# A change to a kernel

A Trainium2 kernel in raw Bass. Each change is traced through the code before it is run; then its result is given, and at the end why.

## The inputs

From the reference program:

~~~python
D_MODEL = 1024
BATCH = 1
SEQ = 256
DEPTH = 2
SC_WIDTH = D_MODEL // 2
SC_KERNEL = 3
MLA_HEADS = 8
MLA_NOPE = 64
MLA_ROPE = 32
MLA_V = 64
MLA_Q_RANK = 384
MLA_KV_RANK = 256
ROPE_BASE = 10000.0
Q_BLOCK = 128
IN_COLS = 3 * SC_WIDTH + MLA_Q_RANK + MLA_KV_RANK + MLA_ROPE
MIX_WIDTH = SC_WIDTH + MLA_HEADS * MLA_V
CONF_KERNEL = 31
CONF_WIDTH = D_MODEL
D_FF = 4 * D_MODEL
N_EVEN = (DEPTH + 1) // 2
N_ODD = DEPTH // 2
EPS = 1e-6
DEPTH_2 = 1
HEAD_DIM = 64
ROPE_THETA = 10000.0
NORM_EPS = 1e-6
NEG_INF = -1e30
DIFF_HEADS = 4
DIFF_V_DIM = 2 * HEAD_DIM
DIFF_WIDTH = DIFF_HEADS * DIFF_V_DIM
NSA_HEADS = 8
NSA_KV_GROUPS = 2
NSA_HEADS_PER_GROUP = NSA_HEADS // NSA_KV_GROUPS
NSA_WIDTH = NSA_HEADS * HEAD_DIM
KV_COLS = NSA_KV_GROUPS * HEAD_DIM
CMP_BLOCK = 32
CMP_STRIDE = 16
CMP_HIDDEN = 4 * HEAD_DIM
SLC_BLOCK = 64
SLC_TOPK = 16
WINDOW = 512
NSA_Q_BLOCK = 64
N_BRANCHES = 3
MIX_WIDTH_2 = DIFF_WIDTH + NSA_WIDTH
_drawn_inputs = setup_inputs
def setup_inputs(seed=0):
    out = dict(first_inputs(seed))
    for name, value in second_inputs(seed + 1).items():
        if name != "x":
            out[name + "_2"] = value
    return out
def setup_inputs(seed=0):
    import zlib
    import numpy as np
    out = dict(_drawn_inputs(seed))
    spreads = {}
    factors = {'even_q_norm': 8.0,
     'even_kv_norm': 7.534,
     'odd_b_pw1': 3.904,
     'odd_ln_b': 4.138,
     'lambda_q1_2': 200.0,
     'lambda_q2_2': 8.0,
     'lambda_k2_2': 8.0,
     'diff_subln_2': 3.244,
     'k_cmp_pos_2': 64.0,
     'v_cmp_pos_2': 4.585,
     'ffn_post_norm_2': 3.014,
     'lambda_k1_2': 8.0,
     'k_cmp_w1_2': 5.223,
     'k_cmp_w2_2': 5.025}
    for name, (base, spread) in spreads.items():
        noise = np.random.default_rng([zlib.crc32(name.encode()), seed]).standard_normal(out[name].shape)
        drawn = base * np.exp(spread * noise) if base else spread * noise
        out[name] = jnp.asarray(drawn.astype(out[name].dtype))
    for name, factor in factors.items():
        out[name] = (out[name] * factor).astype(out[name].dtype)
    return out
~~~

## The kernel

This version passes the check below. Parts that the changes do not touch are left out, as marked.

~~~python
from contextlib import ExitStack
import numpy as np
import concourse.bass as bass
from concourse import mybir
F32 = mybir.dt.float32
F32R = mybir.dt.float32r
BF16 = mybir.dt.bfloat16
I32 = mybir.dt.int32
ALU = mybir.AluOpType
ACT = mybir.ActivationFunctionType
AX = mybir.AxisListType.X
ds = bass.ds
P = 128
T = 256
M = T // P
D = 1024
# ... lines 17 to 21 left out
NOPE, VD, NH = 64, 64, 8
# ... lines 23 to 33 left out
DH = 4
# ... lines 35 to 42 left out
C_CNEG, C_CONE = 512, 544
C_BLK, C_FREQ = 576, 584
C_WIN = 600
C_END = 632
# ... lines 47 to 86 left out
        at = tokens[i] - (first - CONV_PAD)
        inside = (at >= 0) & (at < FFT)
        c[:, C_FWD + i * P:C_FWD + (i + 1) * P] = np.where(inside[:, None], wave(is_sin, at), 0.0)
        at = tokens[i] - first
# ... lines 91 to 116 left out
    def link(self, ins):
        self.count += 1
        ins.then_inc(self.sem, 1)
        self.eng.wait_ge(self.sem, self.count if self.turn is None else self.turn * self.per + self.count)
    def enter(self, turn, per):
        self.turn, self.per, self.at = turn, per, self.count
# ... lines 123 to 126 left out
def two_blocks(nc, a, out):
    with ExitStack() as ctx:
# ... lines 129 to 131 left out
        def S(name):
            if name not in sems:
                sems[name] = ctx.enter_context(nc.semaphore(name))
            return sems[name]
# ... lines 136 to 142 left out
        gain = [sb(f"gain{i}", [P, D]) for i in range(4)]
        cst = sb("cst", [P, C_END])
        col = sb("col", [P, 1, P])
        bc = sb("bc", [P, 1024])
        st = sb("st", [P, 192])
        arena = sb("arena", [P, 10752])
        ident = cst[:, C_ID:C_ID + P]
        causal = cst[:, C_CAUSAL:C_CAUSAL + P]
        def AR(at, *dims, p=P, p0=0):
            n = int(np.prod(dims))
            v = arena[p0:p0 + p, at:at + n]
            if len(dims) == 2:
                return v.rearrange("p (a b) -> p a b", a=dims[0])
            if len(dims) == 3:
                return v.rearrange("p (a b c) -> p a b c", a=dims[0], b=dims[1])
            if len(dims) == 4:
                return v.rearrange("p (a b c d) -> p a b c d", a=dims[0], b=dims[1], c=dims[2])
            return v
# ... lines 161 to 186 left out
        bias_rest = hl2[:, 2:4, :].rearrange("p a n -> p (a n)")
        bias_pw2, bias_dw = bias_rest[:, 0:512], bias_rest[:, 512:1024]
        sel = hl2[:, 4, 0:2 * P].rearrange("p (i t) -> p i t", i=2)
        zb = AR(0, 8, T)
        eb = AR(7152, 8, T)
# ... lines 192 to 198 stand in the diff
        dqkT = AR(3072, 8, T)
        nqT = AR(5120, 4, T)
        kT2 = AR(6144, 2, 2, T)
        dv = AR(8192, M, 512)
        vsw = AR(9216, M, 2, 128)
        od = AR(9728, 8, P)
# ... lines 205 to 208 left out
        pcm = nrm[:, 1, 768:1024].rearrange("p (m h n) -> p m h n", m=2, h=8)
        pc = nrm[:, 0, 0:256].rearrange("p (a h m n) -> p a h m n", a=2, h=4, m=2)
# ... lines 211 to 218 left out
        gates = sb("gates", [P, M, 24])
# ... lines 220 to 232 left out
        both_gains = (gain[0][:, :], AR(8200, D))
# ... lines 234 to 239 left out
        mhalf = st[:, 4:12]
# ... lines 241 to 243 left out
        ss8, rs8 = st[:, 48:56], st[:, 56:64]
# ... lines 245 to 253 left out
        crs = st[:, 128:144]
# ... lines 255 to 344 left out
        with nc.Block() as block:
            @block.sync
            def _(sp):
                def load(n):
                    k, w, srcs = piece[n]
                    if n >= back(n):
                        sp.wait_ge(S("w_split"), n - back(n) + 1)
                    dst = pv(raw, n)
                    for i, src in enumerate(srcs):
                        part = w // len(srcs)
                        sp.dma_start(dst[:, :, i * part:(i + 1) * part], src).then_inc(S(f"landed{slot_of(n)}"), 16)
                def load_gain(s, src):
                    if s >= 4:
                        sp.wait_ge(S("gain_used"), max(s, 6) - 3)
                    sp.dma_start(gain[s % 4][:, :], src.partition_broadcast(P)).then_inc(S(f"gain{s % 4}"), 16)
                gains = [a["sandwich_gains"][i, j, :] for i in range(2) for j in range(4)] + [
                    a["attn_pre_norm_2"][0, :], a["attn_post_norm_2"][0, :],
                    a["ffn_pre_norm_2"][0, :], a["ffn_post_norm_2"][0, :]]
                for m in range(M):
                    sp.dma_start(x[:, m, :], a["x"][0, m * P:(m + 1) * P, :]).then_inc(S(f"x_in{m}"), 16)
# ... lines 365 to 370 left out
                def small(dst, src, sem="small"):
                    sp.dma_start(dst, src).then_inc(S(sem), 16)
# ... lines 373 to 399 left out
                def load_in_loop(n, i, per, src, cols=None):
                    slot = n % RING if per == 4 else (n - FIRST["ffn"]) % FF_RING
                    sp.wait_ge(S("w_split"), i * per + (n - (RING if per == 4 else FF_RING) + 1))
# ... lines 403 to 405 left out
                    sp.dma_start(dst, src).then_inc(S(f"landed{slot}"), 16)
                def load_conv():
# ... lines 408 to 414 left out
                    sp.wait_ge(S("bias_zero"), 1)
# ... lines 416 to 421 left out
                def load_mlp(layer, n0):
# ... lines 423 to 429 left out
                    with sp.Fori(1, MLP_BLOCKS) as i:
                        up(n0 + 2 - 4, i, i)
                        down(n0 + 4 - 4, i - 1, i)
                    if layer == 0:
                        load_gain(4, gains[4])
# ... lines 435 to 437 left out
                load_gain(5, gains[5])
                load_gain(6, gains[6])
                for n in range(FIRST["pw1"], FIRST["mlp1"]):
                    load(n)
                load_gain(7, gains[7])
                load_gain(8, gains[8])
                load_mlp(1, FIRST["mlp1"])
                load_gain(9, gains[9])
# ... lines 446 to 452 stand in the diff
                        for g, w in enumerate((w_gate, w_up)):
                            load_in_loop(n + h, turn, 3, w[:, 4 * h:4 * h + 4, ds(i * 256, 256)], (256 * g, 256 * g + 256))
                gate_up(f0, 0, 0)
# ... lines 456 to 461 stand in the diff
                             w_down[:, 2 * FF_BLOCKS - 2:2 * FF_BLOCKS, :]).then_inc(S(f"landed{slot_of(n)}"), 16)
                for m in range(M):
                    for h in range(2):
                        sp.wait_ge(S("x_new"), 4 * 5 + 2 * m + h + 1)
                        sp.dma_start(out[0, m * P:(m + 1) * P, 512 * h:512 * h + 512], x[:, m, 512 * h:512 * h + 512])\
                            .then_inc(S("stored"), 16)
                sp.wait_ge(S("stored"), 16 * 2 * M)
            @block.gpsimd
            def _(gp):
                me = Steps(gp, S("pool_step"))
                cursor = [0]
                def hi(n):
                    gp.wait_ge(S(f"landed{slot_of(n)}"), landed_at(n))
                    if n >= back(n):
                        gp.wait_ge(S("pe_piece"), n - back(n) + 1)
                    w = width_of(n)
                    gp.tensor_scalar(w_hi[slot_of(n)][:, 0:w], raw[slot_of(n)][:, 0:w], 1.0, 0.0,
                                     ALU.mult, ALU.add).then_inc(S("w_hi"), 1)
                def hi_until(n):
                    while cursor[0] <= min(n, N_PIECES - 1):
                        hi(cursor[0])
                        cursor[0] += 1
                def hi_in_loop(n, turn, per):
                    each = landed_at(n + per) - landed_at(n)
                    gp.wait_ge(S(f"landed{slot_of(n)}"), turn * each + landed_at(n))
                    gp.wait_ge(S("pe_piece"), turn * per + (n - back(n) + 1))
                    gp.sem_inc(S("pool_turn"), 1)
                    gp.tensor_scalar(w_hi[slot_of(n)][:, :], raw[slot_of(n)][:, :], 1.0, 0.0,
                                     ALU.mult, ALU.add).then_inc(S("w_hi"), 1)
                def hi_half(n, j):
                    gp.wait_ge(S(f"landed{n}" if j else f"front_landed{n}"), 16)
                    c = slice(1024 * j, 1024 * j + 1024)
                    ins = gp.tensor_scalar(w_hi[n][:, c], raw[n][:, c], 1.0, 0.0, ALU.mult, ALU.add)
# ... lines 495 to 498 left out
                me.link(gp.memset(mhalf, -0.5))
                squares = [0]
                def row_rsqrt(dst, sums, m, eps=EPS):
# ... lines 502 to 504 left out
                    me.link(gp.tensor_scalar(h, h, sums[:, 2 * m + 1:2 * m + 2], eps, ALU.add, ALU.add))
                    gp.tensor_tensor(dst[:, m:m + 1], h, mhalf[:, 0:1], ALU.pow).then_inc(S("rstd"), 1)
# ... lines 507 to 514 left out
                def gains_product(at, g):
                    for q in (g, g + 1):
                        gp.wait_ge(S(f"gain{q % 4}"), 16 * (q // 4 + 1))
# ... lines 518 to 545 left out
                def first_rsqrt(m):
# ... lines 547 to 549 left out
                    gp.tensor_tensor(rs_pre[:, m:m + 1], h, mhalf[:, 0:1], ALU.pow).then_inc(S("rstd"), 1)
# ... lines 551 to 556 left out
                means = ssx.rearrange("p (m h) -> p m h", m=M)[:, :, 0].unsqueeze(1).to_broadcast([P, 2, M])
                me.link(gp.tensor_scalar(eps4.rearrange("p (a m) -> p a m", a=2), means, EPS, None, ALU.mult))
# ... lines 559 to 561 left out
                me.link(gp.tensor_tensor(ss4, ss4, eps4, ALU.add))
                gp.tensor_tensor(rs4, ss4, mhalf[:, 0:4], ALU.pow).then_inc(S("lat_rstd"), 1)
                gp.wait_ge(S("first_rows"), 1)
                for i, (gate, row) in enumerate(((gate_b, first_row), (gate_c, first_row_2))):
                    gp.wait_ge(S("wide_read"), 2 * i + 2)
                    factor = row.rearrange("p m t -> p (m t)").unsqueeze(1).to_broadcast([P, 4, T])
# ... lines 568 to 587 left out
                for m in range(M):
                    gp.wait_ge(S("ln_stats"), m + 1)
                    me.link(gp.tensor_scalar(ss[:, m:m + 1], mv[:, m, 1:2], EPS, None, ALU.add))
                    gp.tensor_tensor(rstd[:, m:m + 1], ss[:, m:m + 1], mhalf[:, 0:1], ALU.pow)\
                        .then_inc(S("ln_rstd"), 1)
                gp.wait_ge(S("silu"), len(Z_GROUPS))
# ... lines 594 to 602 stand in the diff
                boundary(5, f0 - 1)
                with gp.Fori(0, FF_BLOCKS - 2) as i:
                    for j in range(3):
                        q = f0 + 3 + j
                        base = landed_at(q)
                        each = 32 if (q - f0 - 2) % 3 < 2 else 16
                        gp.wait_ge(S(f"landed{slot_of(q)}"), i * each + base)
                        gp.wait_ge(S("pe_piece"), i * 3 + (q - FF_RING + 1))
                        gp.sem_inc(S("pool_turn"), 1)
                        gp.tensor_scalar(w_hi[slot_of(q)][:, :], raw[slot_of(q)][:, :], 1.0, 0.0,
                                         ALU.mult, ALU.add).then_inc(S("w_hi"), 1)
                cursor[0] = f0 + 3 * (FF_BLOCKS - 1)
# ... lines 615 to 618 left out
            def _(dve):
                me = Steps(dve, S("dve_step"))
                link = me.link
                tt, stt, tsc = dve.tensor_tensor, dve.scalar_tensor_tensor, dve.tensor_scalar
                cursor = [0]
                def lo(n, turn=0, per=0):
                    w = width_of(n)
                    dve.wait_ge(S("w_hi"), turn * per + n + 1)
                    tt(w_lo[slot_of(n)][:, 0:w], raw[slot_of(n)][:, 0:w],
                       w_hi[slot_of(n)][:, 0:w].bitcast(F32), ALU.subtract).then_inc(S("w_split"), 1)
                def lo_until(n):
                    while cursor[0] <= min(n, N_PIECES - 1):
                        lo(cursor[0])
                        cursor[0] += 1
                def lo_half(n, half):
# ... lines 634 to 637 left out
                    ins = tt(w_lo[slot_of(n)][:, c], raw[slot_of(n)][:, c], w_hi[slot_of(n)][:, c].bitcast(F32),
# ... lines 639 to 644 left out
                def piece_done(n, turn=0, per=0):
                    dve.wait_ge(S("pe_piece"), turn * per + n + 1)
                def act_lo(src, k0, n, count, scale=1.0):
                    dve.wait_ge(S("act_hi"), count)
                    dst, high = act_hl[:, k0:k0 + n, T:2 * T], act_hl[:, k0:k0 + n, 0:T].bitcast(F32)
                    if scale == 1.0:
                        tt(dst, src, high, ALU.subtract).then_inc(S("act_lo"), 1)
# ... lines 652 to 661 left out
                def post_gain(m, h=None):
                    if m == 0:
                        g = norms[0]
                        dve.wait_ge(S("tile_out"), outs[0] + 1)
                        dve.wait_ge(S(f"gain{g % 4}"), 16 * (g // 4 + 1))
# ... lines 667 to 673 left out
                def pre_tile_1(g):
                    dve.wait_ge(S(f"gain{g % 4}"), 16 * (g // 4 + 1))
                    stt(pre_1, x[:, 1, :], rs_pre[:, 1:2], gain[g % 4][:, :], ALU.mult, ALU.mult).then_inc(S("pre_1"), 1)
# ... lines 677 to 695 left out
                def pre_tile(m, g):
                    next_rstd()
                    ssqs[0] += 4 if g else 2
                    if m == 0:
                        dve.wait_ge(S(f"gain{g % 4}"), 16 * (g // 4 + 1))
# ... lines 701 to 703 left out
                def post_add_pre(s, m, g):
                    next_rstd()
                    ssqs[0] += 4
                    if m == 0:
                        dve.wait_ge(S(f"gain{g % 4}"), 16 * (g // 4 + 1))
# ... lines 709 to 823 left out
                for i, quarter in enumerate((0.25, 0.0)):
# ... lines 825 to 832 left out
                    tsc(red, red, -3.1415925, None, ALU.max).then_inc(S("angles"), 1)
# ... lines 834 to 852 left out
                for m in range(M):
                    stt(lat[:, m, 0:QR], ps[:, ACC + 2 * m, 0:QR], rs4[:, m:m + 1], bc[:, 0:QR], ALU.mult, ALU.mult)
                    stt(lat[:, m, QR:QR + KVR], ps[:, ACC + 2 * m + 1, 0:KVR], rs4[:, 2 + m:3 + m],
                        bc[:, QR:QR + KVR], ALU.mult, ALU.mult).then_inc(S("lat_normed"), 1)
# ... lines 857 to 894 left out
                def head_max(h):
# ... lines 896 to 899 left out
                    dve.tensor_reduce(nmx[b][:, 0:2], ps[:, b, :].rearrange("p (m t) -> p m t", m=2), AX, ALU.max,
                                      negate=True).then_inc(S("row_max"), 1)
# ... lines 902 to 918 left out
                tt(gate_b, gate_b, gate_c, ALU.mult).then_inc(S("ya"), 1)
# ... lines 920 to 1029 left out
                tsc(ln_shift, mv[:, 1, 0:1], rstd[:, 1:2], -1.0, ALU.mult, ALU.mult).then_inc(S("ln_shift"), 1)
                layer_norm(0, 512, D).then_inc(S("normed"), 1)
                def z_odd(k):
                    dve.wait_ge(S("z_turned"), k + 1)
                    tsc(zb[:, k, :], z_bank(k), vcol("ln_g", k), vcol("ln_b", k), ALU.mult, ALU.add)\
                        .then_inc(S("z_odd"), 1)
                def silu(g):
                    k0, kn = Z_GROUPS[g]
                    dve.wait_ge(S("z_tanh"), g + 1)
                    stt(zb[:, k0:k0 + kn, :], eb[:, k0:k0 + kn, :], 1.0, zb[:, k0:k0 + kn, :], ALU.add, ALU.mult)\
# ... lines 1040 to 1060 left out
                lo_until(FIRST["pw2"] + 3)
                boundary_later(3, FIRST["mlp1"] - 1)
                mlp(FIRST["mlp1"], 1)
                def tab(c, m, *shape):
                    v = cst[:, c + 64 * m:c + 64 * m + 64]
                    for _ in shape:
                        v = v.unsqueeze(1)
                    return v.to_broadcast([P, *shape, 64])
                n = FIRST["w_in_2"]
                lo_until(n + 6)
                piece_done(n + 3)
                kd = tok2.rearrange("p (m a g u d) -> p m a g u d", m=2, a=4, g=2, u=2)
                for m in range(M):
                    src = tall_out(ACC, m, 768).rearrange("p (a v g d) -> p a v g d", a=3, v=2, g=2)[:, :, 0]
                    ta, tb = (t[:, 0:384].rearrange("p (a g d) -> p a g d", a=3, g=2) for t in (t1, t2))
                    link(rope(kd[:, m, 0:3, :, 0, :], src, tab(C_COS, m, 3, 2), tab(C_SIN, m, 3, 2), ta, tb, HD // 2))
                    link(tt(kd[:, m, 0:3, :, 1, :], ta, tb, ALU.add))
# ... lines 1078 to 1084 stand in the diff
                    ins = tt(kcv_of(par, 1), turned_windows(par), kcv_of(par, 0).bitcast(F32), ALU.subtract)
                tt(kcv[:, :, 1, 256:272], pos_cols, kcv[:, :, 0, 256:272].bitcast(F32), ALU.subtract)\
                    .then_inc(S("kcv_lo"), 1)
                def rope_heads(src, m, heads, dst):
                    src = src.rearrange("p (h d) -> p h d", d=HD)
                    ta, tb = (t[:, 0:heads * HD].rearrange("p (h d) -> p h d", d=HD) for t in (t1, t2))
                    link(rope(dst, src, tab(C_COS, m, heads), tab(C_SIN, m, heads), ta, tb, HD // 2))
                lo_until(n + 10)
# ... lines 1093 to 1098 left out
                lo_until(n + 13)
                def rope_queries_2(m):
                    piece_done(n + 11)
                    src = ps[:, ACC + 2 + m, :].rearrange("p (a b d) -> p a b d", a=4, b=2)
                    ta, tb = (t[:, 0:512].rearrange("p (a b d) -> p a b d", a=4, b=2) for t in (t1, t2))
                    link(rope(nqt[m][:, :, 0:2, :], src, tab(C_COS, m, 4, 2), tab(C_SIN, m, 4, 2), ta, tb, HD // 2))
                    link(tt(nqt[m][:, :, 2, :], ta[:, :, 0, :], tb[:, :, 0, :], ALU.add))
                    dve.sem_inc(S("nq_roped"), 1)
                def compressed_hidden():
                    dve.wait_ge(S("hid_tanh"), 1)
                    link(stt(hid_kv, hid_th, 1.0, ps[:, ACC + 1, 0:120], ALU.add, ALU.mult))
                    for c in range(2):
                        ins = dve.tensor_copy(
                            hidrep[:, c].rearrange("p (g r) n -> p g r n", g=2)[:, :, :, 0:15],
                            hidv[:, c, :].rearrange("p (g n) -> p g n", g=2).unsqueeze(2).to_broadcast([P, 2, 4, 15]))
                    ins.then_inc(S("hidc"), 1)
                HEADS = DH + NH
                pcv = nrm[:, 0, 0:256].rearrange("p (r n) -> p r n", n=16)[:, :, 0:15]
                def row_max(u):
                    b, bank = u % 2, score_bank(u)
                    dve.wait_ge(S("att_scores"), u + 1)
                    if u >= 2:
                        dve.wait_ge(S("att_exp"), u - 1)
                    dve.tensor_reduce(nmx[b][:, 0:2], ps[:, bank:bank + 2, 0:128], AX, ALU.max, negate=True)
                    dve.tensor_reduce(nmx[b][:, 2:4], ps[:, bank:bank + 2, 128:384], AX, ALU.max, negate=True)\
                        .then_inc(S("att_max"), 1)
                def weigh(u):
                    b = u % 2
                    dve.wait_ge(S("att_exp"), u + 1)
                    if 4 <= u < DH + 4:
                        dve.wait_ge(S("od"), u - 3)
                    link(dve.reciprocal(rinv[u % 4], rsum[b]))
                    if u < DH:
                        link(stt(cf[b][:, 0:2], rsum[b].rearrange("p (m a) -> p m a", m=2)[:, :, 0], lamn[:, :],
                                 rinv[u % 4].rearrange("p (m a) -> p m a", m=2)[:, :, 1], ALU.mult, ALU.mult))
                        for m, c in enumerate((slice(0, 128), slice(128, 384))):
                            ins = stt(p2[b][:, 0, c], p2[b][:, 1, c], cf[b][:, m:m + 1], p2[b][:, 0, c],
                                      ALU.mult, ALU.add)
                    else:
                        h = u - DH
                        gt = gates[:, :, 3 * h + 1:3 * h + 3]
                        link(tt(cf[b].rearrange("p (m a) -> p m a", m=2), rinv[u % 4].rearrange("p (m a) -> p m a", m=2),
                                gt, ALU.mult))
                        for m, c in enumerate((slice(0, 128), slice(128, 384))):
                            for a_ in range(2):
                                ins = tsc(p2[b][:, a_, c], p2[b][:, a_, c], cf[b][:, 2 * m + a_:2 * m + a_ + 1], None,
                                          ALU.mult)
                    ins.then_inc(S("att_probs"), 1)
                def compressed_kv():
                    dve.wait_ge(S("cmp_kv"), 1)
                    tsc(kcT, ps[:, ACC + 1, 128:158], 0.5, None, ALU.mult).then_inc(S("kcT"), 1)
                    stt(vsel, ps[:, ACC + 1, 192:256].unsqueeze(1).to_broadcast([P, 8, 64]), 0.5,
                        cst[:, C_BLK:C_BLK + 8].unsqueeze(2).to_broadcast([P, 8, 64]), ALU.mult, ALU.mult)\
                        .then_inc(S("vsel"), 1)
                def compressed_shift():
                    dve.wait_ge(S("cscores"), 1)
                    neg = cst[:, C_CNEG:C_CNEG + 32].rearrange("p (m n) -> p m n", m=2)[:, :, 0:15]
                    for par in range(2):
                        ins = tt(pc[:, par, :, :, 0:15],
                                 ps[:, UP + par, 0:128].rearrange("p (h m n) -> p h m n", h=4, m=2)[:, :, :, 0:15],
                                 neg.unsqueeze(1).to_broadcast([P, 4, 2, 15]), ALU.add)
                    ins.then_inc(S("cscores_read"), 1)
                    dve.wait_ge(S("cscores_read"), 1)
                    link(dve.tensor_reduce(cmx, pcv, AX, ALU.max))
                    tt(pcv, pcv, cmx.unsqueeze(2).to_broadcast([P, 16, 15]), ALU.subtract).then_inc(S("cshift"), 1)
# ... lines 1164 to 1194 stand in the diff
                row_max(DH + 1)
                weigh(DH)
                compressed_shift()
                row_max(DH + 2)
                weigh(DH + 1)
                row_max(DH + 3)
                compressed_weigh()
# ... lines 1202 to 1221 stand in the diff
                pair_low_2(3)
                boundary(5, FIRST["ffn"] - 1)
                f0 = FIRST["ffn"]
                def silu_gate(i):
                    for j in range(2):
                        dve.wait_ge(S("ff_half"), 2 * i + j + 1)
                        dst = (gsum, usum)[j]
                        tt(dst, ps[:, UP + 2 * j:UP + 2 * j + 2, 0:T], htmp[:, 2 * j:2 * j + 2, :], ALU.add)\
                            .then_inc(S("ff_sum"), 1)
                    dve.wait_ge(S("ff_tanh"), i + 1)
                    link(stt(gsum, esum, 1.0, gsum, ALU.add, ALU.mult))
                    tt(hb[:, 0:2, :], gsum, usum, ALU.mult).then_inc(S("ff_hidden"), 1)
# ... lines 1234 to 1237 left out
                lo_until(f0 + 2)
                silu_gate(0)
                lo_until(f0 + 3)
                ff_lo(0)
                with dve.Fori(0, FF_BLOCKS - 2) as i:
                    me.enter(i, 1)
                    lo(f0 + 4, i, 3)
                    lo(f0 + 5, i, 3)
                    silu_gate(i + 1)
                    lo(f0 + 6, i, 3)
                    ff_lo(i + 1)
                me.leave(FF_BLOCKS - 2)
                cursor[0] = f0 + 4 + 3 * (FF_BLOCKS - 2)
                lo_until(N_PIECES - 1)
# ... lines 1252 to 1260 left out
            def _(act):
                me = Steps(act, S("act_step"))
                link = me.link
# ... lines 1264 to 1271 left out
                def piece_done(n, turn=0, per=0):
                    act.wait_ge(S("pe_piece"), turn * per + n + 1)
# ... lines 1274 to 1276 left out
                def hi(n):
                    act.wait_ge(S(f"landed{slot_of(n)}"), landed_at(n))
                    act.wait_ge(S("pe_piece"), n - back(n) + 1)
                    act.wait_ge(S("w_hi"), n)
                    w = width_of(n)
                    f(w_hi[slot_of(n)][:, 0:w], raw[slot_of(n)][:, 0:w], ACT.Copy).then_inc(S("w_hi"), 1)
# ... lines 1283 to 1416 left out
                def pair_out(h, sem, bank, k0):
                    act.wait_ge(S(sem), h + 1)
                    act_high(ps[:, bank, 0:T].unsqueeze(1), k0, 1)
                def prob_turned(h):
                    act.wait_ge(S("probs_turned"), h + 1)
# ... lines 1422 to 1425 left out
                def head_exp(h):
                    b = h % 2
                    act.wait_ge(S("row_max"), h + 1)
                    if h >= 3:
                        act.wait_ge(S("probs_turned"), h - 2)
# ... lines 1431 to 1580 left out
                hi(n + 14)
                def hidden_out():
                    piece_done(FIRST["cmp"] + 3)
                    f(hpre, ps[0:67, ACC, :].rearrange("p (a n) -> p a n", a=2), ACT.Copy).then_inc(S("hpre"), 1)
                def queries_turned(swap):
                    for j in range(2):
                        act.wait_ge(S("nq_turned"), 2 * swap + j + 1)
                        f((nqT, nqT_swap)[swap][:, 2 * j:2 * j + 2, :], ps[:, ACC + 2 + j, :].rearrange("p (h t) -> p h t", h=2), ACT.Copy,
                          scale=HD ** -0.5).then_inc(S("nqT"), 1)
                def diff_out(u):
                    act.wait_ge(S("att_out"), u + 1)
                    scale = [rinv[u % 4][:, 2 * m:2 * m + 1] for m in range(M)]
                    for m in range(M):
                        f(od[:, 2 * u + m, :], ps[:, UP + 3, m * P:(m + 1) * P], ACT.Copy, scale=scale[m])
                    for m in range(M):
                        ins = f(od_junk[:, m, :], ps[:, UP + 3, m * P:(m + 1) * P], ACT.Square, scale=scale[m],
                                accum_out=ss8[:, 2 * u + m:2 * u + m + 1])
                    ins.then_inc(S("od"), 1)
                HEADS = DH + NH
                def exponentials(u):
                    b, bank = u % 2, score_bank(u)
                    act.wait_ge(S("att_max"), u + 1)
                    if u >= 2:
                        act.wait_ge(S("att_turned"), u - 1)
                    for m, c in enumerate((slice(0, 128), slice(128, 384))):
                        for j in range(2):
                            k = 2 * m + j
                            ins = f(p2[b][:, j, c], ps[:, bank + j, c], ACT.Exp, bias=nmx[b][:, k:k + 1],
                                    accum_out=rsum[b][:, k:k + 1])
                    ins.then_inc(S("att_exp"), 1)
                def probs_turned(u):
                    act.wait_ge(S("att_turned"), u + 1)
                    if u >= DH + 4:
                        act.wait_ge(S("att_out"), DH + (u - DH) // 2 - 1)
                    elif 2 <= u < DH + 2:
                        act.wait_ge(S("att_out"), u - 1)
                    if u < DH:
                        f(pt2[u % 2][:, 0, :], ps[:, UP + 2, 0:384], ACT.Copy).then_inc(S("att_pT"), 1)
                    else:
# ... lines 1620 to 1666 stand in the diff
                f0 = FIRST["ffn"]
                def gate_half(i, turn):
                    for j in range(2):
                        if j == 0:
                            act.wait_ge(S("front_out"), 2 * MLP_BLOCKS + i + 1)
                        else:
                            piece_done(f0 + 1 if turn is None else f0 + 3, 0 if turn is None else turn, 3)
# ... lines 1674 to 1686 left out
                with act.Fori(0, FF_BLOCKS - 2) as i:
                    gate_half(i + 1, i)
                    piece_done(f0 + 4, i, 3)
# ... lines 1690 to 1696 left out
            def _(pe):
# ... lines 1698 to 1701 left out
                def keep_warm(bank, n):
                    for _ in range(n):
                        mm(ps[:, bank, :], mask_id[:, :], mask_neg[:, :].unsqueeze(1).to_broadcast([P, 4, P]), True, True)
# ... lines 1705 to 1710 left out
                def wide(n, bank, lhs_k0, moving, first, last, k, cols, turn_=0, per=0, read=None, out=False):
# ... lines 1712 to 1731 left out
                    ins.then_inc(S("pe_piece"), 1)
                def tall(n, bank, lhs, lhs_k0, first, last, k, cols, turn_=0, per=0, tiles=range(M), free=True, half=None, apart=2, split=512, low_last=False, k_waits=None):
# ... lines 1734 to 1756 left out
                    if free:
                        ins.then_inc(S("pe_piece"), 1)
# ... lines 1759 to 1787 left out
                def wide_by_tile(n, turn_bank, out=False, halves_between=False):
# ... lines 1789 to 1813 left out
                    for c in range(4):
                        low_part(n, slice(0, T), (c,))
                        ins = low_part(n + 1, slice(0, T), (c,))
                        if c == 3:
                            ins.then_inc(S("pe_piece"), 2)
# ... lines 1819 to 1857 left out
                for h in range(2):
# ... lines 1859 to 1874 left out
                    ins.then_inc(S("pe_piece"), 1)
# ... lines 1876 to 1926 left out
                def turn_head(h):
# ... lines 1928 to 1936 left out
                    ins.then_inc(S("probs_turned"), 1)
# ... lines 1938 to 2026 left out
                def pw(b, h):
# ... lines 2028 to 2031 left out
                    ins.then_inc(S("pe_piece"), 1)
# ... lines 2033 to 2084 left out
                pw_part(n, 0, 1, PW_BANKS[0][1], (2,)).then_inc(S("pe_piece"), 1)
# ... lines 2086 to 2090 left out
                ins.then_inc(S("pe_piece"), 1)
# ... lines 2092 to 2125 left out
                for m in range(M):
# ... lines 2127 to 2134 left out
                    for j in range(4):
# ... lines 2136 to 2138 left out
                        if m == 1 and j < 2:
                            narrow(j, 1, True).then_inc(S("pe_piece"), 1)
                lows[0] += TILE_LOWS
                for j in range(2, 4):
                    arrived(n + j)
                    narrow(j, 0, True)
                    narrow(j, 1, True).then_inc(S("pe_piece"), 1)
# ... lines 2146 to 2170 left out
                def compress(q):
                    a_, h = q // 2, q % 2
                    n = FIRST["cmp"] + q
                    if q == 0:
                        pe.wait_ge(S("dv"), 1)
                    arrived(n)
                    for kk in range(8):
                        at = 8 * h + kk
                        win = kcv[:, a_].rearrange("p i w -> p (i w)")[:, at:at + 529:8]
                        c = slice(256 * a_, 256 * a_ + 256)
                        mm(ps[0:67, ACC, c], win, piece_of(w_hi, n)[:, kk, :], at == 0, False)
                        ins = mm(ps[0:33, ACC, c], win[:, 0:33], piece_of(w_lo, n)[:, kk, :], False, at == 15)
                    ins.then_inc(S("pe_piece"), 1)
                def turn_hidden():
                    pe.wait_ge(S("hpre"), 1)
                    pe.wait_ge(S("dv"), 2)
                    for a_ in range(2):
                        for c in range(2):
                            at = 60 * a_ + 30 * c
                            ins = mm(ps[:, ACC + 1, at:at + 30], hpre[:, a_, c * P:(c + 1) * P],
                                     cst[0:67, C_WIN:C_WIN + 30], True, True)
                    ins.then_inc(S("hid_turned"), 1)
                def turn_queries(swap):
                    pe.wait_ge(S("nq_roped"), 2)
                    for h in range(4):
                        if swap and h % 2 == 0:
                            pe.wait_ge(S("nqT"), h // 2 + 1)
                        for m in range(M):
                            ins = turn(ps[:, ACC + 2 + h // 2, (h % 2) * T + m * P:(h % 2) * T + (m + 1) * P],
                                       nqt[m][:, h].rearrange("p b d -> p (b d)")[:, HD * swap:HD * swap + P])
                        if h % 2:
                            ins.then_inc(S("nq_turned"), 1)
# ... lines 2203 to 2215 left out
                def scores_of(u):
                    if u == 0:
                        pe.wait_ge(S("mask"), 1)
                        pe.wait_ge(S("dqkT"), 3)
                    elif u < DH:
                        pe.wait_ge(S("att_exp"), u)
                    elif u == DH:
                        pe.wait_ge(S("nqT"), 4)
                        pe.wait_ge(S("hpre"), 1)
                    elif u == DH + 1:
                        pe.wait_ge(S("vsel"), 1)
                    else:
                        pe.wait_ge(S("att_exp"), u - 1)
                    if u < DH:
                        pairs = [(dqkT[64 * j:64 * j + 64, u, :], dqkT[64 * j:64 * j + 64, 4 + u, :]) for j in range(2)]
                    else:
                        h = u - DH
                        pairs = [((nqT if j == h % 2 else nqT_swap)[64 * j:64 * j + 64, h // 2, :],
                                  kT2[64 * j:64 * j + 64, j, h // 4, :]) for j in range(2)]
                    ins = causal_scores(score_bank(u), pairs)
                    ins.then_inc(S("att_scores"), 1)
                def turn_of(u):
                    pe.wait_ge(S("att_probs"), u + 1)
                    if u < DH:
                        pe.wait_ge(S("dqkT"), 4)
                        if u:
                            pe.wait_ge(S("att_pT"), u)
                        ins = turn_probs(UP + 2, p2[u % 2][:, 0, :])
                    else:
                        if u == DH:
                            pe.wait_ge(S("cscores_read"), 1)
                        else:
                            pe.wait_ge(S("att_pT"), u)
                        for j in range(2):
                            ins = turn_probs(4 + j, p2[u % 2][:, j, :])
                    ins.then_inc(S("att_turned"), 1)
                def out_of(u):
                    pe.wait_ge(S("att_pT"), u + 1)
                    if u:
                        pe.wait_ge(S("od"), u)
                    pt = pt2[u % 2][:, 0, :]
                    o = ps[:, UP + 3, :]
                    mm(o[:, 0:128], pt[:, 0:128], dv[:, 0, u * P:(u + 1) * P], True, True)
                    mm(o[:, 128:256], pt[:, 128:256], dv[:, 0, u * P:(u + 1) * P], True, False)
                    ins = mm(o[:, 128:256], pt[:, 256:384], dv[:, 1, u * P:(u + 1) * P], False, True)
                    ins.then_inc(S("att_out"), 1)
                def out_of_pair(p):
# ... lines 2263 to 2277 left out
                    ins.then_inc(S("att_out"), 1)
# ... lines 2279 to 2299 left out
                def turn_compressed():
                    pe.wait_ge(S("pcm"), 1)
                    pe.wait_ge(S("od"), DH)
                    for m in range(M):
                        ins = turn(ps[:, UP + 3, m * P:(m + 1) * P], pcm[:, m].rearrange("p h n -> p (h n)"))
                    ins.then_inc(S("pcm_turned"), 1)
                query_block(0)
# ... lines 2307 to 2343 stand in the diff
                turn_of(DH + 5)
                out_of_pair(1)
                pe.wait_ge(S("o_normed"), 1)
                pe.wait_ge(S("att_exp"), DH + 7)
                for h in range(DH):
                    for m in range(M):
                        ins = turn(turned(ACC + 2, h, 1)[:, 0, m * P:(m + 1) * P], od[:, 2 * h + m, :])
                    if h % 2:
                        ins.then_inc(S("turned"), 1)
                turn_of(DH + 6)
                out_of_pair(2)
                turn_of(DH + 7)
# ... lines 2356 to 2361 left out
                f0 = FIRST["ffn"]
# ... lines 2363 to 2367 left out
                wide_by_tile(f0, ACC, out=True)
                gate_up(f0 + 2, 0, 0)
                pe.wait_ge(S("ff_lo"), 1)
                tall(f0 + 4, ACC, hl2, 0, True, False, 2, 1024)
                with pe.Fori(1, FF_BLOCKS - 2) as i:
                    gate_up(f0 + 2, i, 3)
                    pe.wait_ge(S("ff_lo"), i + 1)
                    tall(f0 + 4, ACC, hl2, 0, False, False, 2, 1024, i, 3)
                gate_up(f0 + 2, FF_BLOCKS - 2, 3)
# ... lines 2377 to 2386 left out
                ninth(1, 1).then_inc(S("pe_piece"), 1)
                tenth(1, 1).then_inc(S("pe_piece"), 1)
# ... lines 2389 to 2402 left out
~~~

## The check

Each version is built for the chip and then run in the instruction-level simulator with its race detector on. The run must end, and the outputs must be finite and agree with the reference within bounds. A version can fail by a data race, a semaphore race, a deadlock, NaN or inf, wrong values, a read of memory that it has not written, or a refusal by the build. The simulator fills memory that was never written with NaN and refuses most reads of bytes that still belong to an earlier tile.

## Change 1, to the kernel above

~~~diff
--- before.py
+++ after.py
@@ -192,7 +192,7 @@
         tok2 = AR(0, 2048)
         nqt = [v.rearrange("p (a b d) -> p a b d", a=4, b=3) for v in (
             gain[0][:, 0:768], AR(7168, 768))]
-        nqT_swap = AR(3072, 4, T)
+        nqT_swap = gain[3][:, :].rearrange("p (a t) -> p a t", a=4)
         p2 = [AR(768 * i, 2, 384) for i in range(2)]
         pt2 = [AR(at, 2, 384) for at in (1536, 2304, 4096, 7168)]
         od_junk = AR(7936, M, P)
@@ -446,7 +446,6 @@
                 load_gain(10, gains[10])
                 for n in range(FIRST["w_in_2"], FIRST["ffn"]):
                     load(n)
-                load_gain(11, gains[11])
                 f0 = FIRST["ffn"]
                 def gate_up(n, i, turn):
                     for h in range(2):
@@ -456,6 +455,8 @@
                 with sp.Fori(1, FF_BLOCKS) as i:
                     gate_up(f0 - 1, i, i)
                     load_in_loop(f0 + 1, i, 3, w_down[:, ds((i - 1) * 2, 2), :])
+                sp.wait_ge(S("pe_piece"), f0)
+                load_gain(11, gains[11])
                 n = N_PIECES - 1
                 sp.wait_ge(S("w_split"), n - FF_RING + 1)
                 sp.dma_start(raw[slot_of(n)][:, :].rearrange("p (k n) -> p k n", k=2),
@@ -594,9 +595,34 @@
                 gains_product(1, 5)
                 boundary(3, FIRST["mlp1"] - 1)
                 mlp(FIRST["mlp1"], 1)
+                gate_one, weighed = (bc[:, at:at + 256].rearrange("p (a h m n) -> p a h m n", a=2, h=4, m=2)[:, :, :, :, 0:15]
+                                     for at in (0, 256))
+                gp.wait_ge(S("gates"), 1)
+                one = cst[:, C_CONE:C_CONE + 32].rearrange("p (m n) -> p m n", m=2)[:, :, 0:15]
+                gv = gates[:, :, :].rearrange("p m (h a b) -> p a h m b", a=2, b=3)
+                for par in range(2):
+                    ins = gp.tensor_tensor(gate_one[:, par], one.unsqueeze(1).to_broadcast([P, 4, 2, 15]),
+                                           gv[:, par, :, :, 0].unsqueeze(3).to_broadcast([P, 4, 2, 15]), ALU.mult)
+                me.link(ins)
+                gp.wait_ge(S("cscores_read"), 1)
+                me.link(gp.memset(pcm, 0.0))
+                gp.wait_ge(S("cexp"), 1)
+                for par in range(2):
+                    ins = gp.tensor_tensor(weighed[:, par], pc[:, par, :, :, 0:15], gate_one[:, par], ALU.mult)
+                me.link(ins)
+                gp.wait_ge(S("crs"), 1)
+                crv = crs.rearrange("p (a h m) -> p a h m", a=2, h=4)
+                pmv = pcm.rearrange("p m (h a) n -> p a h m n", a=2)
+                for par in range(2):
+                    ins = gp.tensor_tensor(pmv[:, par, :, :, 0:15], weighed[:, par],
+                                           crv[:, par].unsqueeze(3).to_broadcast([P, 4, 2, 15]), ALU.mult)
+                ins.then_inc(S("pcm"), 1)
                 gp.wait_ge(S("od"), DH)
                 me.link(gp.tensor_scalar(ss8, ss8, 1.0 / P, EPS, ALU.mult, ALU.add))
-                gp.tensor_tensor(rs8, ss8, mhalf, ALU.pow).then_inc(S("diff_rstd"), 1)
+                me.link(gp.tensor_tensor(rs8, ss8, mhalf, ALU.pow))
+                for i in range(8):
+                    ins = gp.tensor_scalar(od[:, i, :], od[:, i, :], rs8[:, i:i + 1], None, ALU.mult)
+                ins.then_inc(S("o_normed"), 1)
                 cursor[0] = FIRST["w_out_2"] + 4
                 gp.wait_ge(S("w_hi"), cursor[0])
                 f0 = FIRST["ffn"]
@@ -1078,7 +1104,8 @@
                 dve.sem_inc(S("roped"), 1)
                 lo_until(n + 7)
                 dve.wait_ge(S("gate_e"), 1)
-                link(tsc(gates[:, :, :], gates[:, :, :], 1.0, 0.5, ALU.add, ALU.mult))
+                tsc(gates[:, :, :], gates[:, :, :], 1.0, 0.5, ALU.add, ALU.mult).then_inc(S("gates"), 1)
+                dve.wait_ge(S("gates"), 1)
                 lo_until(n + 9)
                 dve.wait_ge(S("kcv_hi"), 1)
                 for par in range(2):
@@ -1164,31 +1191,23 @@
                 def compressed_weigh():
                     dve.wait_ge(S("cexp"), 1)
                     link(dve.tensor_reduce(crs, pcv, AX, ALU.add))
-                    link(dve.reciprocal(crs, crs))
-                    crv = crs.rearrange("p (a h m) -> p a h m", a=2, h=4)
-                    gv = gates[:, :, :].rearrange("p m (h a b) -> p a h m b", a=2, b=3)
-                    for par in range(2):
-                        ins = tt(crv[:, par], crv[:, par], gv[:, par, :, :, 0], ALU.mult)
-                    link(ins)
-                    link(tt(pcv, pcv, crs.unsqueeze(2).to_broadcast([P, 16, 15]), ALU.mult))
-                    link(dve.memset(pcm, 0.0))
-                    pmv = pcm.rearrange("p m (h a) n -> p a h m n", a=2)
-                    one = cst[:, C_CONE:C_CONE + 32].rearrange("p (m n) -> p m n", m=2)[:, :, 0:15]
-                    for par in range(2):
-                        ins = tt(pmv[:, par, :, :, 0:15], pc[:, par, :, :, 0:15],
-                                 one.unsqueeze(1).to_broadcast([P, 4, 2, 15]), ALU.mult)
-                    ins.then_inc(S("pcm"), 1)
+                    dve.reciprocal(crs, crs).then_inc(S("crs"), 1)
                 def pair_low_2(p):
                     his[0] += 1
                     act_lo(ps[:, 6 + p % 2, 0:T].unsqueeze(1), 4 + p, 1, his[0])
-                for u in range(3):
-                    row_max(u)
-                    lo_until(n + 14 + u)
-                    weigh(u)
-                    if u < 2:
-                        rope_queries_2(u)
+                row_max(0)
+                lo_until(n + 14)
+                weigh(0)
+                rope_queries_2(0)
+                row_max(1)
+                rope_queries_2(1)
+                lo_until(n + 15)
+                row_max(2)
+                weigh(1)
+                lo_until(n + 16)
+                weigh(2)
+                compressed_hidden()
                 row_max(3)
-                compressed_hidden()
                 compressed_kv()
                 row_max(DH)
                 weigh(3)
@@ -1202,20 +1221,22 @@
                 weigh(DH + 2)
                 dve.wait_ge(S("pcm_turned"), 1)
                 dve.tensor_copy(pcT, ps[:, UP + 3, 0:256]).then_inc(S("pcT"), 1)
-                for u in range(DH + 4, HEADS):
-                    row_max(u)
-                    if u < HEADS - 1:
-                        weigh(u - 1)
-                dve.wait_ge(S("diff_rstd"), 1)
-                tt(od, od, rs8.unsqueeze(2).to_broadcast([P, 8, P]), ALU.mult).then_inc(S("o_normed"), 1)
-                weigh(HEADS - 2)
+                row_max(DH + 4)
+                weigh(DH + 3)
+                row_max(DH + 5)
+                weigh(DH + 4)
+                row_max(DH + 6)
+                weigh(DH + 5)
+                row_max(DH + 7)
                 pair_low_2(0)
-                weigh(HEADS - 1)
+                weigh(DH + 6)
+                weigh(DH + 7)
                 for j in range(2):
                     his[0] += 1
                     dve.wait_ge(S("act_hi"), his[0])
                     stt(act_hl[:, 2 * j:2 * j + 2, T:2 * T], turned(ACC + 2, 2 * j, 2), subln,
                         act_hl[:, 2 * j:2 * j + 2, 0:T].bitcast(F32), ALU.mult, ALU.subtract).then_inc(S("act_lo"), 1)
+                lo_until(n + 17)
                 pair_low_2(1)
                 pair_low_2(2)
                 lo_until(n + 19)
@@ -1620,47 +1641,51 @@
                         f(pt2[(u - DH) % 4], ps[:, 4:6, 0:384], ACT.Copy).then_inc(S("att_pT"), 1)
                 exponentials(0)
                 hi(n + 15)
+                exponentials(1)
                 probs_turned(0)
-                exponentials(1)
                 hi(n + 16)
+                hi(n + 17)
+                queries_turned(0)
+                exponentials(2)
+                hidden_out()
+                probs_turned(1)
                 diff_out(0)
-                probs_turned(1)
-                exponentials(2)
-                diff_out(1)
-                hidden_out()
-                queries_turned(0)
                 act.wait_ge(S("hid_turned"), 1)
                 f(hid_th, ps[:, ACC + 1, 0:120], ACT.Tanh, scale=0.5).then_inc(S("hid_tanh"), 1)
                 queries_turned(1)
+                diff_out(1)
+                exponentials(3)
                 probs_turned(2)
-                exponentials(3)
                 exponentials(DH)
                 diff_out(2)
+                exponentials(DH + 1)
                 probs_turned(3)
-                exponentials(DH + 1)
                 act.wait_ge(S("cshift"), 1)
                 pcv = nrm[:, 0, 0:256].rearrange("p (r n) -> p r n", n=16)[:, :, 0:15]
                 f(pcv, pcv, ACT.Exp).then_inc(S("cexp"), 1)
-                diff_out(3)
                 probs_turned(DH)
                 exponentials(DH + 2)
+                diff_out(3)
+                probs_turned(DH + 1)
                 exponentials(DH + 3)
-                probs_turned(DH + 1)
-                for u in range(DH + 4, HEADS):
-                    probs_turned(u - 2)
-                    exponentials(u)
-                    if u == HEADS - 2:
-                        pair_out(DH, "att_out", 6, 4)
+                probs_turned(DH + 2)
+                exponentials(DH + 4)
+                exponentials(DH + 5)
+                probs_turned(DH + 3)
+                pair_out(DH, "att_out", 6, 4)
+                probs_turned(DH + 4)
+                exponentials(DH + 6)
+                probs_turned(DH + 5)
+                exponentials(DH + 7)
                 for j in range(2):
                     turns[0] += 1
                     act.wait_ge(S("turned"), turns[0])
                     act_high(turned(ACC + 2, 2 * j, 2), 2 * j, 2, subln)
+                probs_turned(DH + 6)
+                hi(n + 18)
                 pair_out(DH + 1, "att_out", 7, 5)
-                probs_turned(HEADS - 2)
-                hi(n + 17)
-                hi(n + 18)
+                probs_turned(DH + 7)
                 pair_out(DH + 2, "att_out", 6, 6)
-                probs_turned(HEADS - 1)
                 hi(n + 19)
                 pair_out(DH + 3, "att_out", 7, 7)
                 boundary(5, FIRST["ffn"] - 1)
@@ -2307,37 +2332,37 @@
                 scores_of(0)
                 query_block(1)
                 scores_of(1)
+                compress(0)
                 turn_of(0)
-                compress(0)
-                out_of(0)
                 compress(1)
+                compress(2)
                 scores_of(2)
-                turn_of(1)
-                compress(2)
-                out_of(1)
                 turn_queries(0)
                 compress(3)
+                turn_of(1)
+                turn_queries(1)
+                out_of(0)
+                turn_hidden()
                 scores_of(3)
-                turn_hidden()
-                turn_queries(1)
-                turn_of(2)
+                out_of(1)
                 compressed_kv()
                 scores_of(DH)
+                turn_of(2)
+                scores_of(DH + 1)
                 out_of(2)
-                scores_of(DH + 1)
                 turn_of(3)
                 compressed_scores()
                 scores_of(DH + 2)
+                turn_of(DH)
                 out_of(3)
-                turn_of(DH)
                 scores_of(DH + 3)
                 turn_of(DH + 1)
                 scores_of(DH + 4)
                 turn_compressed()
+                turn_of(DH + 2)
                 scores_of(DH + 5)
-                turn_of(DH + 2)
+                turn_of(DH + 3)
                 out_of_pair(0)
-                turn_of(DH + 3)
                 scores_of(DH + 6)
                 turn_of(DH + 4)
                 scores_of(DH + 7)
~~~

### Trace

**1. Hunks in order.**
- `nqT_swap` moves from `AR(3072, 4, T)` to all of `gain[3]` (4·256 = 1024 columns).
- SP moves `load_gain(11)` behind the FF loop and adds a wait on `pe_piece`.
- Pool takes over the `pcm` work. It writes `gate_one` and `weighed` in `bc[:, 0:512]`, and also `pcm` and `od`. `diff_rstd` disappears.
- DVE signals a new semaphore `gates` instead of a link.
- `compressed_weigh` shrinks to sum, reciprocal and semaphore `crs`. The order of `row_max`, `weigh`, `rope_queries_2` and `lo_until` changes.
- ACT reorders exponentials, `probs_turned`, `diff_out` and `hi`.
- PE reorders scores, turns, compression and outputs.

**2. Can `gain[3]` hold `nqT_swap`?** Gain 7 lived there. Its consumers belong to the MLP1 boundary, ahead of the w_in_2 products. ACT's write waits `nq_turned` 3 and 4, hence `nq_roped` 2 and `piece_done(n + 11)`. The old text let gain 11 land in this buffer once SP's loads ahead of it were issued and `gain_used` had reached 8, so an unordered scratch user here would already have raced. `nqt[0]` already sits in `gain[0]`, made by the same `sb` call, so view and dtype agree. PE reads 64-partition slices starting at 0 or 64.

**3. Does the gain 11 DMA overwrite live queries?** `sp.wait_ge(S("pe_piece"), f0)` needs every piece below f0 complete, including w_out_2. Those matmuls follow all scores on PE, and the Trainium skill's tensor engine page says that matmuls complete in program order. The reads are over. Could the delay deadlock? The SP loop needs only `w_split` progress. Gain 11 is `ffn_post_norm_2`, wanted after the last FF output, while `boundary(5, ...)` precedes FF and concerns gains 9 and 10. The boundary bodies are left out, but the gain list gives that assignment. No cycle is visible.

**4. Pool arithmetic.** Old: pcm = exp · (1/sum · gate) · one. New: `gate_one` = one · gate, `weighed` = exp · `gate_one`, pcm = `weighed` · `crs`. These are equal up to rounding. Shapes: `gate_one[:, par]` is [P,4,2,15]; `gv[:, par, :, :, 0].unsqueeze(3)` broadcasts to the same, and `crv` likewise. All operands are SBUF, so the Pool PSUM ban is not touched. Each dependent pair has `me.link`; the two `par` halves are independent. DVE no longer rewrites `pcv`, so DVE's reduction and Pool's product only both read it. `crs` is read after `wait_ge(S("crs"), 1)`, set by the reciprocal, which itself follows a link.

**5. Is `pcm` free at the memset?** Pool waits `cscores_read` 1, implying that the compressed scores and all earlier PE work are complete, plus DVE up to that point. The columns 15 of each 16 get zero from the memset, linked before the writes. `turn_compressed` waits `pcm` 1. Good.

**6. Is `bc` free?** Its printed use is the layer-0 latent norm at `bc[:, 0:QR]`, long past. Pool writes only after `gates` 1, late in DVE's w_in_2 work. Other users stand in left-out lines, so this stays an unseen risk.

**7. `od` scaling.** Pool waits `od` 4 and links `ss8`, then links `rs8`. Eight `tensor_scalar` calls use a [P,1] scalar each. The last signals `o_normed`, which PE waits on. `S("gates")` sharing a name with an SBUF tensor is no new pattern: `gain0` is both. DVE's own wait on `gates` replaces the link.

**8. Run of heads 0 to 3.** exp0 lets PE issue s1. DVE weigh0, rope0, row_max1, rope1. ACT hi15, then exp1 (`att_max` 2). PE compress0, turn0 (`att_probs` 1), compress1, compress2 (lo n+14 is done), s2 (`att_exp` 2), turn_queries(0) (`nq_roped` 2), compress3 (lo n+15). ACT pT0, hi16, hi17, queries0, exp2 (`att_max` 3, turned 1), hidden_out after compress3. PE turn1 (`att_probs` 2), turn_queries(1), out0, turn_hidden, s3 (`att_exp` 3), out1 (pT 2, `od` 1). ACT pT1, diff_out0, tanh, queries1, diff_out1, exp3. exp3 needs row_max3, which follows compressed_hidden, which needs tanh, which precedes exp3. No cycle.

**9. Heads 4 to 7.** compressed_kv gives `vsel`; s4 has `nqT` 4. PE turn2, s5, out2 (pT 3, `od` 2), turn3 (`att_probs` 4). ACT pT2, exp4, diff_out2, exp5 (`att_max` 6), pT3, cexp. DVE weigh4 and compressed_shift precede. PE turn4 has `cscores_read`; out3 needs pT 4 and `od` 3. ACT pT4 needs `att_out` 3, which is out2, ahead of turn4. exp6, diff_out3 (`att_out` 4), pT5. PE s7 has exp 6. PE turn5, s8 (`att_exp` 7), turn_compressed (`pcm`, `od` 4). DVE weigh6 stands before its `pcm_turned` wait, so turn6 is fed.

**10. Heads 8 to 11.** exp8 needs turned 7 (turn6) and row_max8. exp9 needs turned 8 (turn7), whose probabilities come from weigh7, and scores 10 with `att_exp` 8: satisfied. pT7, pair_out 0 (`att_out` 5), pT8. exp10 needs turned 9, fed by weigh8. s11 has `att_exp` 10; row_max11 precedes pair_low_2(0), whose high part is already issued. ACT's `turned` waits fall before pT10, matching PE, which turns `od` before turn_of(DH+6). pair_out 1 has `att_out` 6. The waits of `out_of_pair` are left out; nothing printed closes a ring.

**11. Buffer reuse.** `p2[b]`: exp(u) waits `att_turned` u−1, after weigh(u−2) and its turn; that also covers `rsum`. `nmx`: row_max waits `att_exp` u−1. `rinv[u % 4]`: weigh(u) for u = 4 to 7 waits `od` u−3. `pt2[0]` at u=4 waits `att_out` 3, `pt2[1]` at u=5 waits 4, u=8 and 9 wait 5, and u=10 and 11 wait 6. `pt2[3]` shares `nqt[1]` but is written after both query turns. `pt2[2]` overlays `dqkT`, after s3.

**12. Earlier compress(0) and query turns.** Bank ACC was read by DVE and ACT during w_in_2. scores_of(1) waits `att_exp` 1, reached after row_max0 and exp0, hence after everything earlier on both queues. compress(0) behind it is ordered. turn_queries(1) now precedes s3, which reads `dqkT` at 3072 to 4096: the old `nqT_swap` would have been hit, and the move to `gain[3]` removes it. compressed_hidden may now overlap s3; where `hidrep` lies is left out.

**13. Weight pieces.** hi(n+17) waits `pe_piece` n+17−back+1. With a ring of 4 this is compress(1) complete, and it needs no later ACT work; landing needs lo(n+13), already issued. A ring of 3 needs compress(2), equally ahead. DVE's lo(n+16) waits `w_hi` n+17, from hi16, issued before exp2. hi and lo keep ascending order, and high/low activation counts keep the order pair 0, j0, j1, pairs 1 to 3.

**14. Weighing.** No fault was found in printed lines. The riskiest new access is ACT's write of `nqT_swap` in `gain[3]` against gain 11's DMA, closed by `sp.wait_ge(S("pe_piece"), f0)`. Residual doubt lies in the hidden uses of `bc` and in the place of `hidrep`. The forecast is that the version passes.

Verdict before the run: it passes the check (chance of passing: 77 in 100).

### Result

The version passed the check. It also gave the right result on a Trainium2 chip.

## Why change 1 passed

A near version failed with a data race:

~~~text
RaceCondition: Single-core race (core 0)
WRITE(arena) without proper synchronization with prior op READ(arena) which is PE instruction #3358, but this WRITE is only synchronized with PE instructions through #3357.
Prior Instruction I-5737 :  PE Matmult wait:S[att_exp]>=3 out=[dt.float32@ps_set+2048:[[4096, 128], [1, 128]]] in=[dt.float32@arena_set+4864:[[10752, 64], [1, 128]], dt.float32@arena_set+3840:[[10752, 64], [1, 128]]] start_tensor_calc=True stop_tensor_calc=False tile_size=(64, 128) tile_position=(0, 0) 
[cut]
~~~

From that version to this one:

~~~diff
--- before.py
+++ after.py
@@ -193,5 +193,5 @@
         nqt = [v.rearrange("p (a b d) -> p a b d", a=4, b=3) for v in (
             gain[0][:, 0:768], AR(7168, 768))]
-        nqT_swap = AR(3072, 4, T)
+        nqT_swap = gain[3][:, :].rearrange("p (a t) -> p a t", a=4)
         p2 = [AR(768 * i, 2, 384) for i in range(2)]
         pt2 = [AR(at, 2, 384) for at in (1536, 2304, 4096, 7168)]
@@ -447,5 +447,4 @@
                 for n in range(FIRST["w_in_2"], FIRST["ffn"]):
                     load(n)
-                load_gain(11, gains[11])
                 f0 = FIRST["ffn"]
                 def gate_up(n, i, turn):
@@ -457,4 +456,6 @@
                     gate_up(f0 - 1, i, i)
                     load_in_loop(f0 + 1, i, 3, w_down[:, ds((i - 1) * 2, 2), :])
+                sp.wait_ge(S("pe_piece"), f0)
+                load_gain(11, gains[11])
                 n = N_PIECES - 1
                 sp.wait_ge(S("w_split"), n - FF_RING + 1)
~~~

The easiest break is `turn_queries(1)`, which PE now issues before `scores_of(3)`. ACT's `queries_turned(1)` waits for `hid_turned` 1 (earlier on its queue) and `nq_turned` 3 and 4. PE signals all of these before `scores_of(3)`, so nothing orders ACT's write after that read.

The near version keeps `nqT_swap = AR(3072, 4, T)`, columns 3072 to 4095. Its message names a PE Matmult with `wait:S[att_exp]>=3`, reading arena at 3840 and 4864. These are `dqkT` rows 3 and 7 (3072 + 3·256 and 3072 + 7·256), so it is `scores_of(3)`. The unnamed write is likely ACT's second half of `nqT_swap`, 3584 to 4095. Synchronization through only #3357 fits `turn_hidden`, directly ahead in PE order.

In the old kernel, `scores_of(3)` preceded `turn_queries(1)`, so the `nq_turned` wait covered the read. Here `gain[3]` holds the swap, and the overlap is gone. Gain 11 uses the same buffer; `sp.wait_ge(S("pe_piece"), f0)` holds its DMA until the pieces below `f0` are done, after the score reads. Without that wait: not run.

The rule, from the code and message: a write needs a wait that covers every other engine's last read of its bytes. The tensor engine page supports PE matmul completion order.

The trace in hindsight. Step 12 decided it: "the old `nqT_swap` would have been hit, and the move to `gain[3]` removes it", just as the near run shows. Step 3 closed the new buffer's DMA. One detail of step 12 is false: s3 "reads `dqkT` at 3072 to 4096". It reads row 3, 3840 to 4095, and row 7, 4864 to 5119; the 3072 to 4095 range is the whole query half. The conclusion stands, since row 3 lies inside the old swap.

Step 6 (other users of `bc`), step 12 (place of `hidrep`), step 10 (`out_of_pair` waits) and step 13 (ring size, first compression piece) rested on left-out lines or a guess. The simulator pass settles those doubts for the checker; the chip result was right as well.

To carry over. When work is reordered so that a buffer's producer signal comes before another reader of the overlaid bytes, recompute the overlay and ask whether the writer's waits still cover that reader. If the buffer moves, check the next load into its new home too.
